# A change to a kernel

A Trainium2 kernel in Tile. Each change is traced through the code before it is run; then its result is given, and at the end why.

## The inputs

From the reference program:

~~~python
D_MODEL = 1024
BATCH = 1
SEQ = 256
DEPTH = 4
N_MIXERS = 3
BLOCK = 128
N_BUCKETS = 32
MAX_DISTANCE = 128
N_BIAS_CH = 16
DA_HEADS = 8
DA_QK_DIM = 64
DA_V_DIM = 2 * DA_QK_DIM
SB_HEADS = 16
SB_DIM = D_MODEL // SB_HEADS
SW_Q_HEADS = 16
SW_KV_HEADS = 4
SW_DIM = 64
SW_WINDOW = 128
D_FF = 2752
CONV_W = 3
EPS = 1e-6
NEG = -1e30
N_A = (DEPTH + 2) // 3
N_B = (DEPTH + 1) // 3
N_C = DEPTH // 3
DEPTH_2 = 1
D_MIX = D_MODEL
N_ATTN_HEADS = 8
ATTN_HEAD_DIM = 64
D_ATTN = N_ATTN_HEADS * ATTN_HEAD_DIM
D_POOL = D_MIX - D_ATTN
POOL_WINDOWS = (2, 4, 8, 16)
N_POOL_GROUPS = len(POOL_WINDOWS)
POOL_GROUP_DIM = D_POOL // N_POOL_GROUPS
D_IN = 3 * D_ATTN + D_POOL
MOBA_BLOCK = 256
MOBA_TOPK = 3
Q_CHUNK = 32
N_MEM = 256
XA_HEADS = 4
XA_HEAD_DIM = D_MODEL // XA_HEADS
D_FF_2 = 2816
MACARON_WEIGHT = 0.5
RMS_EPS = 1e-6
_drawn_inputs = setup_inputs
def setup_inputs(seed=0):
    out = dict(first_inputs(seed))
    for name, value in second_inputs(seed + 1).items():
        if name != "x":
            out[name + "_2"] = value
    return out
def setup_inputs(seed=0):
    import zlib
    import numpy as np
    out = dict(_drawn_inputs(seed))
    spreads = {}
    factors = {'sw_sinks': 4.658}
    for name, (base, spread) in spreads.items():
        noise = np.random.default_rng([zlib.crc32(name.encode()), seed]).standard_normal(out[name].shape)
        drawn = base * np.exp(spread * noise) if base else spread * noise
        out[name] = __import__('jax').numpy.asarray(drawn.astype(out[name].dtype))
    for name, factor in factors.items():
        out[name] = (out[name] * factor).astype(out[name].dtype)
    return out
~~~

## The kernel

This version passes the check below.

~~~python
import math
from contextlib import ExitStack, contextmanager
import numpy as np
import concourse.bacc as bacc
import concourse.bass as bass
import concourse.tile as tile
from concourse import bass_utils, mybir
F32 = mybir.dt.float32
F32R = mybir.dt.float32r
AF = mybir.ActivationFunctionType
OP = mybir.AluOpType
AX = mybir.AxisListType
PSUM = bass.MemoryType.PSUM
DRAM = bass.MemoryType.DRAM
ORDER = mybir.DependencyInfo(mybir.DependencyClass.NoSync, mybir.DependencyReason.DATA)
P = 128
T = 256
D = 1024
KT = 8
DEPTH = 4
D_FF = 2752
D_FF2 = 2816
NEG = -1e30
EPS = 1e-6
N_UNITS = 564
N_CHUNKS = N_UNITS // 2
GAINS = (
    ["attn_norm%d" % i for i in range(DEPTH)] + ["ffn_norm%d" % i for i in range(DEPTH)]
    + ["final_norm", "ffn1_pre_g_2", "ffn1_post_g_2", "mix_pre_g_2", "mix_post_g_2", "xa_pre_g_2",
       "mem_g_2", "xa_post_g_2", "ffn2_pre_g_2", "ffn2_post_g_2"]
)
GAIN_COL = {n: KT * i for i, n in enumerate(GAINS)}
CONV_COL = KT * len(GAINS)
N_UP = 43
SUBLN_COL = CONV_COL + DEPTH * 4 * N_UP
PSCALE_COL = SUBLN_COL + 2
SINK_COL = PSCALE_COL + 4
N_VEC = SINK_COL + 32
SW_HEADS = []
for _p in range(2):
    for _r in range(4):
        SW_HEADS.append((8 * _p + _r, 8 * _p + 4 + _r))
def up_cols(i):
    if i < 21:
        return [np.arange(128 * i, 128 * i + 128), np.arange(D_FF + 128 * i, D_FF + 128 * i + 128)]
    a = np.arange(128 * 21, D_FF)
    return [np.concatenate([a, D_FF + a])]
def t5_bucket(dist):
    d = np.maximum(dist, 0)
    large = 16 + (np.log(np.maximum(d, 1).astype(np.float32) / 16) / math.log(8.0) * 16).astype(np.int32)
    return np.where(d < 16, d, np.minimum(large, 31))
class Act:
    def __init__(self, h, l):
        self.h, self.l, self.done = h, l, set()
class Net:
    def __init__(self, tc, ctx, A):
        self.tc = tc
        self.nc = tc.nc
        self.A = A
        self.side = []
        self.silus = []
        pool = lambda n, b, **k: ctx.enter_context(tc.tile_pool(name=n, bufs=b, **k))
        self.const = pool("const", 1)
        self.res = pool("res", 1)
        self.stage = pool("stage", 4)
        self.wsp = pool("wsp", 5)
        self.tmp = pool("tmp", 2)
        self.pu = pool("pu", 3, space=PSUM)
        self.psd = pool("psd", 5, space=PSUM)
        self.dram = pool("dram", 1, space=DRAM)
        self.rec = []
        self.pos = 0
        self.n_dma = 0
        self.n_split = 0
        self.chunks = {}
        self.wunits = {}
        self.AHEAD = 3
        self.lo_engines = "V"
        self.lo_count = 0
        self.bt_bufs = 3
    def dma_to(self, c):
        while self.n_dma <= min(c, N_CHUNKS - 1):
            i = self.n_dma
            t = self.stage.tile([P, 2048], F32, tag="stage", name="stage")
            if i == 0:
                for q in range(4):
                    self.nc.sync.dma_start(out=t[:, q * 512:q * 512 + 512], in_=self.A["w"][i, :, q * 512:q * 512 + 512])
            else:
                self.nc.sync.dma_start(out=t, in_=self.A["w"][i])
            self.chunks[i] = t
            self.n_dma += 1
    def split_to(self, u):
        nc = self.nc
        while self.n_split <= min(u, N_UNITS - 1):
            i = self.n_split
            self.dma_to(i // 2 + 3)
            src = self.chunks[i // 2][:, (i % 2) * 1024:(i % 2) * 1024 + 1024]
            hi = self.wsp.tile([P, 1024], F32R, tag="whi", name="whi")
            lo = self.wsp.tile([P, 1024], F32R, tag="wlo", name="wlo")
            e = self.lo_engines[self.lo_count % len(self.lo_engines)]
            self.lo_count += 1
            eng = nc.gpsimd if e == "P" else nc.vector
            step = 512 if i < 2 else 1024
            for o in range(0, 1024, step):
                s = slice(o, o + step)
                nc.scalar.activation(hi[:, s], src[:, s], AF.Copy)
                eng.tensor_tensor(lo[:, s], src[:, s], hi[:, s].bitcast(F32), OP.subtract)
            self.wunits[i] = (hi, lo)
            self.n_split += 1
    def take(self, n=1):
        u, o = divmod(self.pos, 8)
        assert o + n <= 8
        if o == 4:
            self.split_to(u + self.AHEAD)
            self.wunits.pop(u - 1, None)
        self.pos += n
        hi, lo = self.wunits[u]
        return hi[:, o * 128:(o + n) * 128], lo[:, o * 128:(o + n) * 128]
    def wblock(self, name, idx, rows, cols):
        self.rec.append((name, idx, rows, cols))
        return self.take(1)
    def mm(self, out, lhsT, rhs, start, stop):
        self.nc.tensor.matmul(out, lhsT, rhs, start=start, stop=stop, skip_group_check=True)
    def fm(self, specs, act, kts, first=True, last=True, rows=None):
        ah, al = act.h, act.l
        for kt in kts:
            rw = rows[kt] if rows is not None else np.arange(128 * kt, 128 * kt + 128)
            n = len(rw)
            while kt not in act.done:
                self.tick(True)
            for out, name, idx, cols, clear in specs:
                hi, lo = self.wblock(name, idx, rw, cols)
                self.mm(out, hi[:n], ah[:n, kt], first and clear and kt == kts[0], False)
                self.mm(out, hi[:n], al[:n, kt], False, False)
                self.mm(out, lo[:n], ah[:n, kt], False, last and kt == kts[-1])
                self.tick()
    def tm(self, outs, name, idx, cols, act):
        ah, al = act.h, act.l
        for kt in range(KT):
            rw = np.arange(128 * kt, 128 * kt + 128)
            self.rec.append((name, idx, rw, cols[:128]))
            self.rec.append((name, idx, rw, cols[128:]))
            hi, lo = self.take(2)
            for t in range(2):
                ts = slice(128 * t, 128 * t + 128)
                self.mm(outs[t], ah[:, kt, ts], hi, kt == 0, False)
                self.mm(outs[t], al[:, kt, ts], hi, False, False)
                self.mm(outs[t], ah[:, kt, ts], lo, False, kt == KT - 1)
            self.tick()
    def spawn(self, gen, delay=0):
        self.side.append([self.pos + delay, gen])
    def tick(self, force=False):
        for item in list(self.side):
            if item in self.side and (force or item[0] <= self.pos):
                try:
                    item[0] = self.pos + next(item[1])
                except StopIteration:
                    self.side.remove(item)
    def drain(self):
        while self.side:
            self.tick(True)
    def ubank(self):
        return self.pu.tile([P, 512], F32, tag="u", name="u")
    def sbank(self):
        return self.psd.tile([P, 512], F32, tag="s", name="s")
    def gain(self, name, j):
        c = GAIN_COL[name] + j
        return self.vec[:, c:c + 1]
    def after(self, later, earlier):
        self.tc.add_manual_dep(later, earlier.name, ORDER, reason="activation table order")
    def pin(self):
        p = self.nc.scalar.preload_act_table_set("natural_log_exp_and_others").ins
        for i in self.silus:
            self.after(p, i)
        self.silus = []
        self.pinned = p
    def exp_ln(self, out, in_, func, **kw):
        i = self.nc.scalar.activation(out, in_, func, **kw).ins
        self.after(i, self.pinned)
    def silu(self, out, in_):
        i = self.nc.scalar.activation(out, in_, AF.Silu).ins
        self.after(i, self.pinned)
        self.silus.append(i)
    def new_act(self, tag="xt", pool=None):
        pool = pool or self.res
        h = pool.tile([P, KT, T], F32R, tag=tag + "h", name=tag + "h")
        l = pool.tile([P, KT, T], F32R, tag=tag + "l", name=tag + "l")
        return Act(h, l)
    def scaled_split(self, act, j, src, gcol):
        nc = self.nc
        h, l = act.h, act.l
        act.done.add(j)
        nc.scalar.activation(h[:, j], src, AF.Copy, scale=gcol)
        nc.vector.scalar_tensor_tensor(l[:, j], src, gcol, h[:, j].bitcast(F32), op0=OP.mult, op1=OP.subtract)
    def sumsq(self, j, src, n=KT, scale=None, key="ss"):
        nc = self.nc
        kw = {} if scale is None else {"scale": scale}
        if j == 0:
            self.acc = getattr(self, "acc", {})
            self.acc[key] = self.tmp.tile([P, T], F32, tag="acc" + key, name="acc" + key, bufs=1)
            nc.scalar.activation(self.acc[key], src, AF.Square, **kw)
            return
        sq = self.tmp.tile([P, T], F32, tag="sq", name="sq")
        nc.scalar.activation(sq, src, AF.Square, **kw)
        eng = nc.vector if j >= n - 2 or self.pos == 0 else nc.gpsimd
        eng.tensor_tensor(self.acc[key], self.acc[key], sq, OP.add)
    def ones_sum(self, acc):
        ps = self.sbank()
        self.mm(ps[:, :T], self.ones, acc, True, True)
        return ps[:, :T]
    def rsqrt_of(self, out, src, scale):
        nc = self.nc
        ln = self.tmp.tile([P, T], F32, tag="ln", name="ln", bufs=1)
        self.exp_ln(ln, src, AF.Ln, scale=scale, bias=self.eps)
        self.exp_ln(out, ln, AF.Exp, scale=-0.5)
    def norm_r(self, key="ss"):
        r = self.tmp.tile([P, T], F32, tag="r", name="r")
        self.rsqrt_of(r, self.ones_sum(self.acc[key]), 1.0 / D)
        return r
    def start_norm(self, f=None, tok=False, delay=10):
        self.r = self.rq = self.rtok = None
        def gen():
            self.r = self.norm_r()
            if f is not None:
                self.rq = self.tmp.tile([P, T], F32, tag="rq", name="rq", bufs=1)
                self.nc.scalar.activation(self.rq, self.r, AF.Copy, scale=f)
            yield 4
            if tok:
                self.rtok = self.tok_r(self.r)
        self.spawn(gen(), delay)
    def tok_r(self, r):
        ps = self.sbank()
        for t in range(2):
            self.nc.tensor.transpose(ps[:, 128 * t:128 * t + 128], r[:, 128 * t:128 * t + 128], self.ident)
        rt = self.tmp.tile([P, 2], F32, tag="rtok", name="rtok")
        self.nc.vector.tensor_copy(rt, ps[:, 0:T].rearrange("p (t c) -> p t c", t=2)[:, :, 0])
        return rt
    def feed(self, act, j, g):
        self.scaled_split(act, j, self.x[:, j], self.gain(g, j))
        self.sumsq(j, self.x[:, j])
    def out_proj(self, name, idx, act, rows, evac, order=tuple(range(KT))):
        cols = [np.arange(128 * c, 128 * c + 128) for c in range(KT)]
        banks = [self.ubank(), self.ubank()]
        at = lambda c: banks[c // 2][:, (c % 2) * T:(c % 2) * T + T]
        self.fm([(at(c), name, idx, cols[c], c % 2 == 0) for c in range(4)], act, order, rows=rows)
        self.drain()
        for c in range(4):
            evac(c, at(c))
        for c in range(4, KT):
            evac(c, self.unit(name, idx, cols[c], act, rows=rows))
    def residual_evac(self, act, g):
        def evac(c, ps):
            self.nc.vector.tensor_tensor(self.x[:, c], self.x[:, c], ps, OP.add)
            self.feed(act, c, g)
        return evac
    def scores(self, pool, qT, kT, khalf, bt, init):
        nc = self.nc
        s = pool.tile([P, 2, 384], F32, tag="s", name="s")
        mx = pool.tile([P, 4], F32, tag="mx", name="mx")
        ps = [self.sbank(), self.sbank()]
        for j in range(2):
            hs = slice(64 * j, 64 * j + 64)
            self.mm(ps[j][:, 0:128], qT[hs, 0:128], kT[hs, 0:128], True, True)
            self.mm(ps[j][:, 128:384], qT[hs, 128:256], kT[hs, 0:256], True, True)
        for j in range(2):
            for t in range(2):
                sl = slice(0, 128) if t == 0 else slice(128, 384)
                bs = slice(128, 256) if t == 0 else slice(0, 256)
                nc.vector.tensor_tensor_reduce(
                    s[:, j, sl], ps[j][:, sl], bt[:, j, bs], 1.0, init(j), OP.add, OP.max,
                    mx[:, 2 * j + t:2 * j + t + 1])
        nm = pool.tile([P, 4], F32, tag="nm", name="nm")
        sm = pool.tile([P, 4], F32, tag="sm", name="sm")
        nc.vector.tensor_scalar(nm, mx, -1.0, None, op0=OP.mult)
        for j in range(2):
            for t in range(2):
                sl = slice(0, 128) if t == 0 else slice(128, 384)
                c = 2 * j + t
                self.exp_ln(s[:, j, sl], s[:, j, sl], AF.Exp, bias=nm[:, c:c + 1],
                                     accum_out=sm[:, c:c + 1])
        return s, nm, sm
    def transposed(self, pool, a, ps):
        for i, o in ((0, 0), (1, 128), (2, 256)):
            self.nc.tensor.transpose(ps[:, o:o + 128], a[:, o:o + 128], self.ident)
    def load_bias(self, pool, kind, chans):
        bt = pool.tile([P, 2, 256], F32, tag="bt", name="bt", bufs=self.bt_bufs)
        c0, c1 = chans
        if kind == "alibi":
            self.nc.sync.dma_start(out=bt, in_=self.A["alibi"][c0:c0 + 2].rearrange("h p c -> p h c"))
            return bt
        first = self.rows_d[kind, c0]
        src = bass.AP(tensor=first.tensor, offset=first.offset + 127,
                      ap=[[383, P], [384 * P * (c1 - c0), 2], [1, 256]])
        self.nc.sync.dma_start(out=bt, in_=src)
        return bt
    def split_from(self, act, j, src):
        nc = self.nc
        h, l = act.h, act.l
        act.done.add(j)
        nc.scalar.activation(h[:, j], src, AF.Copy)
        nc.vector.tensor_tensor(l[:, j], src, h[:, j].bitcast(F32), OP.subtract)
    def da_head(self, pool, oT, h, slot, q, k, vget):
        nc = self.nc
        bt = self.bts.pop(h)
        s, nm, sm = self.scores(pool, q, k, None, bt, lambda j: -3e38)
        if h + 2 < 8:
            self.bts[h + 2] = self.load_bias(pool, 0, (2 * h + 4, 2 * h + 5))
        rs = pool.tile([P, 4], F32, tag="rs", name="rs")
        nc.vector.reciprocal(rs, sm)
        nc.vector.tensor_scalar(rs[:, 2:4], rs[:, 2:4], self.nlam[:, slot:slot + 1], None, op0=OP.mult)
        a = pool.tile([P, 384], F32, tag="a", name="a")
        for t in range(2):
            sl = slice(0, 128) if t == 0 else slice(128, 384)
            nc.vector.tensor_scalar(a[:, sl], s[:, 0, sl], rs[:, t:t + 1], None, op0=OP.mult)
            nc.vector.scalar_tensor_tensor(a[:, sl], s[:, 1, sl], rs[:, 2 + t:3 + t], a[:, sl],
                                           op0=OP.mult, op1=OP.add)
        yield 14
        ps = self.sbank()
        self.transposed(pool, a, ps)
        aT = pool.tile([P, 384], F32, tag="aT", name="aT")
        nc.scalar.activation(aT, ps[:, 0:384], AF.Copy)
        yield 3
        while vget(h) is None:
            yield 1
        v, vo = vget(h)
        po = self.sbank()
        o = po[:, 0:T]
        self.mm(o, v[:, 0, vo:vo + 128], aT[:, 0:256], True, False)
        self.mm(po[:, 128:256], v[:, 1, vo:vo + 128], aT[:, 256:384], False, True)
        sq = pool.tile([P, T], F32, tag="osq", name="osq")
        nc.scalar.activation(sq, o, AF.Square)
        yield 3
        ss = self.ones_sum(sq)
        ro = pool.tile([P, T], F32, tag="ro", name="ro")
        self.rsqrt_of(ro, ss, 1.0 / 128)
        f = pool.tile([P, T], F32, tag="of", name="of")
        nc.vector.scalar_tensor_tensor(f, o, self.subln[:, slot:slot + 1], ro, op0=OP.mult, op1=OP.mult)
        self.split_from(oT, h, f)
    def sb_block(self, pool, oT, b, q, k, vget):
        nc = self.nc
        zm = pool.tile([P, 2, 384], F32, tag="s", name="zm")
        e = pool.tile([P, 2, 384], F32, tag="e", name="e")
        sp = pool.tile([P, 2, 384], F32, tag="sp", name="sp")
        sh = pool.tile([P, 2, 384], F32R, tag="sh", name="sh")
        sl = pool.tile([P, 2, 384], F32R, tag="sl", name="sl")
        for j in range(2):
            hs = slice(64 * j, 64 * j + 64)
            ps = self.sbank()
            self.mm(ps[:, 0:256], k[hs, 0:128], q[hs, 0:256], True, True)
            self.mm(ps[:, 256:384], k[hs, 128:256], q[hs, 128:256], True, True)
            nc.vector.tensor_tensor(zm[:, j], ps[:, 0:384], self.sbmask, OP.add)
            nc.scalar.activation(e[:, j], zm[:, j], AF.Abs)
            self.exp_ln(e[:, j], e[:, j], AF.Exp, scale=-1.0)
            self.exp_ln(e[:, j], e[:, j], AF.Ln, bias=1.0)
            nc.vector.scalar_tensor_tensor(sp[:, j], zm[:, j], 0.0, e[:, j], op0=OP.max, op1=OP.add)
            nc.scalar.activation(sh[:, j], sp[:, j], AF.Copy)
            nc.vector.tensor_tensor(sl[:, j], sp[:, j], sh[:, j].bitcast(F32), OP.subtract)
        yield 24
        aT = pool.tile([P, 2, 384], F32, tag="aT2", name="aT2")
        c0 = self.sbank().rearrange("p (j q) -> p j q", j=2)
        c1 = self.sbank()[:, 0:256].rearrange("p (j q) -> p j q", j=2)
        for n, t in enumerate((sh, sl)):
            self.mm(c0, self.tri_r, t[:, :, 0:256], n == 0, False)
            self.mm(c0[:, :, 128:256], self.ones_r, t[:, :, 256:384], False, n == 1)
            self.mm(c1, self.tri_r, t[:, :, 256:384], n == 0, n == 1)
        nc.vector.tensor_tensor(aT[:, :, 0:256], zm[:, :, 0:256], c0, OP.subtract)
        nc.vector.tensor_tensor(aT[:, :, 256:384], zm[:, :, 256:384], c1, OP.subtract)
        self.exp_ln(aT, aT, AF.Exp)
        yield 6
        while vget(b) is None:
            yield 1
        self.pv_pair(oT, b, aT, vget(b), (0, 1))
    def pv_pair(self, oT, b, aT, vv, heads):
        v, vo = vv
        po = self.sbank()
        for j in range(2):
            vs = slice(vo + 64 * heads[j], vo + 64 * heads[j] + 64)
            hs = slice(64 * j, 64 * j + 64)
            self.mm(po[hs, 0:256], v[:, 0, vs], aT[:, j, 0:256], True, False)
            self.mm(po[hs, 128:256], v[:, 1, vs], aT[:, j, 256:384], False, True)
        self.split_from(oT, b, po[:, 0:T])
    def sm_block(self, pool, oT, b, q, k, vget, sinks, nxt):
        nc = self.nc
        bt = self.bts.pop(b)
        if sinks is None:
            init = lambda j: -3e38
        else:
            init = lambda j: sinks[:, 2 * j:2 * j + 1]
        s, nm, sm = self.scores(pool, q, k, None, bt, init)
        nxt(b)
        if sinks is not None:
            es = pool.tile([P, 4], F32, tag="es", name="es")
            nc.vector.tensor_tensor(es, sinks, nm, OP.add)
            self.exp_ln(es, es, AF.Exp)
            nc.vector.tensor_tensor(sm, sm, es, OP.add)
        rs = pool.tile([P, 4], F32, tag="rs", name="rs")
        nc.vector.reciprocal(rs, sm)
        for j in range(2):
            for t in range(2):
                sl = slice(0, 128) if t == 0 else slice(128, 384)
                nc.vector.tensor_scalar(s[:, j, sl], s[:, j, sl], rs[:, 2 * j + t:2 * j + t + 1], None, op0=OP.mult)
        yield 24
        aT = pool.tile([P, 2, 384], F32, tag="aT2", name="aT2")
        for j in range(2):
            ps = self.sbank()
            self.transposed(pool, s[:, j], ps)
            nc.scalar.activation(aT[:, j], ps[:, 0:384], AF.Copy)
        yield 3
        while vget(b) is None:
            yield 1
        self.pv_pair(oT, b, aT, vget(b), (0, 1))
    def scaled(self, pool, ps, r, tag, bufs=4):
        t = pool.tile([P, T], F32, tag=tag, name=tag, bufs=bufs)
        self.nc.vector.tensor_tensor(t, ps, r, OP.mult)
        return t
    def v_unit(self, pool, name, idx, c0, xt, bufs=2):
        bank = self.ubank()
        outs = [bank[:, 0:256], self.ubank()[:, 0:256]]
        self.tm(outs, name, idx, np.arange(c0, c0 + 256), xt)
        v = pool.tile([P, 2, 256], F32, tag="v", name="v", bufs=bufs)
        for t in range(2):
            self.nc.scalar.activation(v[:, t], outs[t], AF.Copy, scale=self.rtok[:, t:t + 1])
        return v
    def unit(self, name, idx, cols, act, kts=tuple(range(KT)), rows=None):
        u = self.ubank()
        self.fm([(u[:, :T], name, idx, cols, True)], act, kts, rows=rows)
        return u[:, :T]
    def units(self, name, idx, cols, act, kts=tuple(range(KT)), rows=None):
        us = [self.ubank()[:, :T] for _ in cols]
        self.fm([(u, name, idx, c, True) for u, c in zip(us, cols)], act, kts, rows=rows)
        return us
    def attn_layer(self, layer, xt):
        mixer, slot = layer % 3, layer // 3
        with ExitStack() as st:
            pool = st.enter_context(self.tc.tile_pool(name="attn%d" % layer, bufs=2))
            oT = self.new_act("o", st.enter_context(self.tc.tile_pool(name="attno%d" % layer, bufs=1)))
            name = ("da_w_qkv", "sb_w_qkv", "sw_w_qkv")[mixer]
            blk = lambda c: np.arange(c, c + 128)
            self.start_norm(0.125, True)
            if layer == 0:
                self.spawn(self.small_constants(), 10)
            vs = {}
            rows = None
            self.lo_engines = "VVP"
            if mixer == 2:
                self.bts = {b: self.load_bias(pool, 1, SW_HEADS[b]) for b in range(2)}
                vget = lambda b: vs.get(0) and (vs[0], 128 * (b // 4))
                def nxt(b):
                    if b + 2 < 8:
                        self.bts[b + 2] = self.load_bias(pool, 1, SW_HEADS[b + 2])
                def block(b, ps):
                    q = self.scaled(pool, ps, self.rq, "q")
                    sk = self.vec[:, SINK_COL + 4 * b:SINK_COL + 4 * b + 4]
                    self.spawn(self.sm_block(pool, oT, b, q, kk[b // 4], vget, sk, nxt), 2)
                rows = [np.concatenate([np.arange(64 * h, 64 * h + 64) for h in SW_HEADS[b]]) for b in range(8)]
                k0, k1, q0 = self.units(name, slot, [blk(D), blk(D + 128), rows[0]], xt)
                kk = [self.scaled(pool, k, self.r, "k%d" % i, 1) for i, k in enumerate((k0, k1))]
                block(0, q0)
                vs[0] = self.v_unit(pool, name, slot, D + 256, xt)
                for b in range(1, 8):
                    block(b, self.unit(name, slot, rows[b], xt))
            else:
                vget = lambda h: vs.get(h // 2) and (vs[h // 2], 128 * (h % 2))
                early = layer == 0
                if early:
                    vs[0] = self.v_unit(pool, name, slot, 2 * D, xt, 3)
                if mixer == 0:
                    self.bts = {h: self.load_bias(pool, 0, (2 * h, 2 * h + 1)) for h in range(2)}
                for h in range(8):
                    cols = [blk(128 * h), blk(D + 128 * h)]
                    if h == 0:
                        q, k = self.units(name, slot, cols, xt)
                        q = self.scaled(pool, q, self.rq, "q")
                        k = self.scaled(pool, k, self.r, "k")
                    else:
                        q = self.scaled(pool, self.unit(name, slot, cols[0], xt), self.rq, "q")
                        k = self.scaled(pool, self.unit(name, slot, cols[1], xt), self.r, "k")
                    if mixer == 0:
                        self.spawn(self.da_head(pool, oT, h, slot, q, k, vget), 2)
                    else:
                        self.spawn(self.sb_block(pool, oT, h, q, k, vget), 2)
                    if h % 2 and h // 2 not in vs:
                        vs[h // 2] = self.v_unit(pool, name, slot, 2 * D + 128 * (h - 1), xt, 3)
            xf = self.new_act()
            self.out_proj("w_o", layer, oT, rows, self.residual_evac(xf, "ffn_norm%d" % layer))
        return xf
    def ffn_layer(self, layer, xf, nxt):
        nc = self.nc
        name = "ffn_w_up"
        cv = lambda i, part, tap: self.vec[:, CONV_COL + ((layer * 4 + tap) * N_UP + 2 * i + part):][:, 0:1]
        with ExitStack() as st:
            pool = st.enter_context(self.tc.tile_pool(name="ffn%d" % layer, bufs=2))
            gp = st.enter_context(self.tc.tile_pool(name="ffng%d" % layer, bufs=1))
            gh = gp.tile([P, 22, T], F32R, tag="gh", name="gh")
            gl = gp.tile([P, 22, T], F32R, tag="gl", name="gl")
            ga = Act(gh, gl)
            ub = [gp.tile([P, 2, 258], F32, tag="ub%d" % i, name="ub%d" % i) for i in range(3)]
            for t in ub:
                nc.gpsimd.memset(t[:, :, 0:2], 0.0)
            self.lo_engines = "VP"
            self.start_norm(delay=12)
            order = [0, 21] + list(range(1, 21))
            lead = [up_cols(0), up_cols(21)]
            banks = [self.ubank(), self.ubank()]
            self.fm([(b[:, p * T:p * T + T], name, layer, cols, p == 0)
                     for b, parts in zip(banks, lead) for p, cols in enumerate(parts)], xf, range(KT))
            for n, i in enumerate(order):
                parts = up_cols(i)
                np_ = len(parts)
                if n < 2:
                    bank = banks[n]
                else:
                    bank = self.ubank()
                    for p, cols in enumerate(parts):
                        self.fm([(bank[:, p * T:p * T + T], name, layer, cols, True)], xf, range(KT))
                r = self.r
                u = ub[n % 3]
                nc.vector.tensor_tensor(
                    u[:, 0:np_, 2:258], bank[:, 0:np_ * T].rearrange("p (a t) -> p a t", t=T),
                    r.unsqueeze(1).to_broadcast([P, np_, T]), OP.mult)
                y = pool.tile([P, 2, T], F32, tag="y", name="y")
                for p in range(np_):
                    nc.scalar.activation(y[:, p], u[:, p, 2:258], AF.Identity, scale=cv(i, p, 2), bias=cv(i, p, 3))
                    for tap in (1, 0):
                        nc.vector.scalar_tensor_tensor(y[:, p], u[:, p, tap:tap + T], cv(i, p, tap), y[:, p],
                                                       op0=OP.mult, op1=OP.add)
                m = P if np_ == 2 else 64
                gs = pool.tile([P, T], F32, tag="gs", name="gs")
                self.silu(gs[:m], y[:m, 0])
                g = pool.tile([P, T], F32, tag="g", name="g")
                if np_ == 2:
                    nc.vector.tensor_tensor(g, gs, y[:, 1], OP.mult)
                else:
                    nc.scalar.activation(g[:64], y[64:128, 0], AF.Copy)
                    nc.vector.tensor_tensor(g[:64], gs[:64], g[:64], OP.mult)
                nc.scalar.activation(gh[:m, i], g[:m], AF.Copy)
                nc.vector.tensor_tensor(gl[:m, i], g[:m], gh[:m, i].bitcast(F32), OP.subtract)
            self.pin()
            xn = self.new_act()
            rows = [np.arange(128 * kt, min(128 * kt + 128, D_FF)) for kt in range(22)]
            self.lo_engines = "VVP"
            def after(c, ps):
                nc.vector.tensor_tensor(self.x[:, c], self.x[:, c], ps, OP.add)
                nxt(xn, c)
            self.down("ffn_w_down", layer, ga, order, after, rows)
        return xn
    def down(self, name, idx, act, order, after, rows=None):
        act.done.update(range(22))
        cols = [np.arange(128 * c, 128 * c + 128) for c in range(KT)]
        for c, u in enumerate(self.units(name, idx, cols[:2], act, order, rows)):
            after(c, u)
        for c in range(2, KT):
            after(c, self.unit(name, idx, cols[c], act, order, rows))
    def swiglu(self, tag, xt, rget, after):
        nc = self.nc
        with ExitStack() as st:
            pool = st.enter_context(self.tc.tile_pool(name=tag, bufs=2))
            gp = st.enter_context(self.tc.tile_pool(name=tag + "g", bufs=1))
            gh = gp.tile([P, 22, T], F32R, tag="gh", name="gh")
            gl = gp.tile([P, 22, T], F32R, tag="gl", name="gl")
            ga = Act(gh, gl)
            self.lo_engines = "VVP"
            rget()
            names = ["%s_%s_2" % (tag, w) for w in ("w_gate", "w_up")]
            blk = lambda i: np.arange(128 * i, 128 * i + 128)
            banks = [self.ubank(), self.ubank()]
            self.fm([(banks[i][:, p * T:p * T + T], names[p], 0, blk(i), p == 0) for i in range(2) for p in range(2)],
                    xt, range(KT))
            for i in range(22):
                if i < 2:
                    bank = banks[i]
                else:
                    bank = self.ubank()
                    for p in range(2):
                        self.fm([(bank[:, p * T:p * T + T], names[p], 0, blk(i), True)], xt, range(KT))
                r = self.r
                u = pool.tile([P, 2, T], F32, tag="u", name="u")
                nc.vector.tensor_tensor(u, bank.rearrange("p (a t) -> p a t", t=T),
                                        r.unsqueeze(1).to_broadcast([P, 2, T]), OP.mult)
                gs = pool.tile([P, T], F32, tag="gs", name="gs")
                self.silu(gs, u[:, 0])
                g = pool.tile([P, T], F32, tag="g", name="g")
                nc.vector.tensor_tensor(g, gs, u[:, 1], OP.mult)
                nc.scalar.activation(gh[:, i], g, AF.Copy)
                nc.vector.tensor_tensor(gl[:, i], g, gh[:, i].bitcast(F32), OP.subtract)
            self.pin()
            self.down(tag + "_w_down_2", 0, ga, range(22), after)
    def post_evac(self, gcol):
        def after(c, ps):
            self.nc.scalar.activation(self.f[:, c], ps, AF.Copy, scale=gcol(c))
            self.sumsq(c, ps, key="post")
        return after
    def post_apply(self, act, g):
        nc = self.nc
        r = self.norm_r("post")
        yield 2
        for c in range(KT):
            eng = nc.gpsimd if c % 2 else nc.vector
            eng.tensor_tensor(self.f[:, c], self.f[:, c], r, OP.mult)
            nc.vector.tensor_tensor(self.x[:, c], self.x[:, c], self.f[:, c], OP.add)
            self.feed(act, c, g)
            yield 4
    def finish(self, out):
        nc = self.nc
        r = self.norm_r("post")
        for c in range(KT):
            eng = nc.gpsimd if c % 3 == 2 else nc.vector
            eng.tensor_tensor(self.f[:, c], self.f[:, c], r, OP.mult)
            eng.tensor_tensor(self.x[:, c], self.x[:, c], self.f[:, c], OP.add)
            nc.sync.dma_start(out=out[:, c], in_=self.x[:, c])
    def mem_units(self, n0, n1):
        nc = self.nc
        for n in range(n0, n1):
            if n < 8:
                if n == 0:
                    def rmem():
                        self.rmem = self.norm_r("mem")
                        yield 6
                        self.rmtok = self.tok_r(self.rmem)
                    self.spawn(rmem(), 0)
                ps = self.unit("xa_wkv_2", 0, np.arange(128 * n, 128 * n + 128), self.mt)
                nc.vector.tensor_tensor(self.mK[:, n], ps, self.rmem, OP.mult)
            elif n % 2 == 0:
                i = (n - 8) // 2
                outs = [self.ubank()[:, 0:256], self.ubank()[:, 0:256]]
                self.tm(outs, "xa_wkv_2", 0, np.arange(D + 256 * i, D + 256 * i + 256), self.mt)
                for t in range(2):
                    nc.scalar.activation(self.mV[:, t, 256 * i:256 * i + 256], outs[t], AF.Copy,
                                         scale=self.rmtok[:, t:t + 1])
    def pool_group(self, pool, oT, g, ps):
        nc = self.nc
        p = pool.tile([P, 272], F32, tag="pp", name="pp")
        nc.gpsimd.memset(p[:, 0:16], 0.0)
        nc.vector.tensor_tensor(p[:, 16:272], ps, self.r, OP.mult)
        ic = pool.tile([P, T], F32, tag="ic", name="ic", bufs=1)
        nc.sync.dma_start(out=ic, in_=self.A["invcnt"][g])
        yield 1
        src = p
        for i in range(g + 1):
            sh = 1 << i
            dst = pool.tile([P, 272], F32, tag="ps%d" % (i % 2), name="ps%d" % (i % 2), bufs=1)
            nc.gpsimd.memset(dst[:, 0:sh], 0.0)
            nc.gpsimd.tensor_tensor(dst[:, sh:272], src[:, sh:272], src[:, 0:272 - sh], OP.add)
            src = dst
        d = pool.tile([P, T], F32, tag="pd", name="pd", bufs=1)
        nc.gpsimd.tensor_tensor(d, src[:, 16:272], ic, OP.mult)
        nc.gpsimd.tensor_tensor(d, d, p[:, 16:272], OP.subtract)
        yield 12
        b = self.sbank()
        y = b[:, :T]
        self.mm(y, self.pool_w[:, g], d, True, True)
        self.scaled_split(oT, 4 + g, y, self.vec[:, PSCALE_COL + g:PSCALE_COL + g + 1])
    def mix(self, xt, pool, oT):
        self.bt_bufs = 2
        self.lo_engines = "VVP"
        self.bts = {b: self.load_bias(pool, "alibi", (2 * b, 2 * b + 1)) for b in range(2)}
        vs = {}
        vget = lambda b: vs.get(b // 2) and (vs[b // 2], 128 * (b % 2))
        def nxt(b):
            if b + 2 < 4:
                self.bts[b + 2] = self.load_bias(pool, "alibi", (2 * b + 4, 2 * b + 5))
        for b in range(4):
            c = np.arange(128 * b, 128 * b + 128)
            if b == 0:
                self.start_norm(0.125, True)
                p, q, k = self.units("w_in_2", 0, [1536 + c, c, 512 + c], xt)
                self.spawn(self.pool_group(pool, oT, b, p))
                q = self.scaled(pool, q, self.rq, "q", 3)
                k = self.scaled(pool, k, self.r, "k", 3)
            else:
                self.spawn(self.pool_group(pool, oT, b, self.unit("w_in_2", 0, 1536 + c, xt)))
                q = self.scaled(pool, self.unit("w_in_2", 0, c, xt), self.rq, "q", 3)
                k = self.scaled(pool, self.unit("w_in_2", 0, 512 + c, xt), self.r, "k", 3)
            self.spawn(self.sm_block(pool, oT, b, q, k, vget, None, nxt), 2)
            if b % 2:
                vs[b // 2] = self.v_unit(pool, "w_in_2", 0, 1024 + 128 * (b - 1), xt, bufs=2)
    def xa_head(self, pool, oT, h, q):
        nc = self.nc
        ps = self.sbank()
        for t in range(2):
            for kt in range(2):
                self.mm(ps[:, 256 * t:256 * t + 256], q[kt][:, 128 * t:128 * t + 128], self.mK[:, 2 * h + kt],
                        kt == 0, kt == 1)
        mx = pool.tile([P, 4], F32, tag="mx", name="mx")
        sm = pool.tile([P, 4], F32, tag="sm", name="sm")
        rs = pool.tile([P, 4], F32, tag="rs", name="rs")
        s = pool.tile([P, 2, 256], F32, tag="s", name="s")
        nc.vector.tensor_reduce(mx[:, 0:2], ps.rearrange("p (t m) -> p t m", t=2), AX.X, OP.max)
        nc.vector.tensor_scalar(mx[:, 2:4], mx[:, 0:2], -1.0, None, op0=OP.mult)
        for t in range(2):
            self.exp_ln(s[:, t], ps[:, 256 * t:256 * t + 256], AF.Exp, bias=mx[:, 2 + t:3 + t],
                                 accum_out=sm[:, t:t + 1])
        nc.vector.reciprocal(rs[:, 0:2], sm[:, 0:2])
        for t in range(2):
            nc.vector.tensor_scalar(s[:, t], s[:, t], rs[:, t:t + 1], None, op0=OP.mult)
        yield 10
        pt = self.sbank()
        for kt in range(2):
            for t in range(2):
                nc.tensor.transpose(pt[:, 256 * kt + 128 * t:256 * kt + 128 * t + 128],
                                    s[:, t, 128 * kt:128 * kt + 128], self.ident)
        aT = pool.tile([P, 2, 256], F32, tag="aT2", name="aT2")
        nc.scalar.activation(aT, pt.rearrange("p (k q) -> p k q", k=2), AF.Copy)
        yield 3
        po = self.sbank()
        for e in range(2):
            for kt in range(2):
                self.mm(po[:, 256 * e:256 * e + 256], self.mV[:, kt, 256 * h + 128 * e:256 * h + 128 * e + 128],
                        aT[:, kt], kt == 0, kt == 1)
        h_, l_ = oT.h, oT.l
        oT.done.update((2 * h, 2 * h + 1))
        nc.scalar.activation(h_[:, 2 * h:2 * h + 2], po.rearrange("p (e q) -> p e q", e=2), AF.Copy)
        nc.vector.tensor_tensor(l_[:, 2 * h:2 * h + 2], po.rearrange("p (e q) -> p e q", e=2),
                                h_[:, 2 * h:2 * h + 2].bitcast(F32), OP.subtract)
    def xa(self, xt, pool, oT):
        self.lo_engines = "VVP"
        self.start_norm(1.0 / 16)
        blk = lambda n: np.arange(128 * n, 128 * n + 128)
        for h in range(4):
            ps = self.units("xa_wq_2", 0, [blk(2 * h), blk(2 * h + 1)], xt)
            q = [self.scaled(pool, p, self.rq, "q", 5) for p in ps]
            self.spawn(self.xa_head(pool, oT, h, q), 2)
    def prelude(self, small):
        nc, A, c = self.nc, self.A, self.const
        tile_ = lambda n, s, d=F32: c.tile(s, d, name=n)
        self.x = self.res.tile([P, KT, T], F32, name="x")
        self.vec = tile_("vec", [P, N_VEC])
        self.rb = small.tile([32, 16], F32, name="rb")
        self.oh = small.tile([32, 384], F32, name="oh")
        self.mk = small.tile([16, 2, 384], F32, name="mk")
        self.rv = small.tile([16, 2, 384], F32, name="rv")
        self.lamt = small.tile([P, 4, 2, 64], F32, name="lamt")
        self.lprod = small.tile([P, 4, 64], F32, name="lprod")
        self.tri = small.tile([P, P], F32, name="tri")
        self.ident = tile_("ident", [P, P])
        self.ones = tile_("ones", [P, P])
        self.ones_r = tile_("ones_r", [P, P], F32R)
        self.tri_r = tile_("tri_r", [P, P], F32R)
        self.eps = tile_("eps", [P, 1])
        self.sbmask = tile_("sbmask", [P, 384])
        self.pool_w = tile_("pool_w", [P, 4, P])
        self.nlam = tile_("nlam", [P, 2])
        self.subln = tile_("subln", [P, 2])
        self.ghalf = tile_("ghalf", [P, 2, KT])
        self.gfin = tile_("gfin", [P, KT])
        nc.scalar.dma_start(out=self.vec[:, :CONV_COL], in_=A["vec"][:, :CONV_COL])
        self.dma_to(0)
        for t, n in ((self.rb, "rel_bias"), (self.oh, "onehot"), (self.mk, "bmask"), (self.ident, "ident")):
            nc.gpsimd.dma_start(out=t, in_=A[n])
        for j in range(0, KT, 2):
            nc.scalar.dma_start(out=self.x[:, j:j + 2], in_=A["xT"][:, j:j + 2])
        self.dma_to(1)
        self.pin()
        nc.vector.memset(self.ones, 1.0)
        nc.vector.memset(self.eps, EPS)
        xt = self.new_act()
        self.scaled_split(xt, 0, self.x[:, 0], self.gain("attn_norm0", 0))
        self.split_to(0)
        self.bias_rows()
        for j in range(1, KT):
            self.scaled_split(xt, j, self.x[:, j], self.gain("attn_norm0", j))
            if j in (3, 5, 7):
                self.split_to(j // 2)
        for j in range(KT):
            self.sumsq(j, self.x[:, j])
        self.dma_to(3)
        return xt
    def bias_rows(self):
        nc = self.nc
        pb = self.sbank()
        self.mm(pb[:16, 0:384], self.rb, self.oh, True, True)
        self.rows_d = self.dram.tile([2, 16, P, 384], F32, name="rows_d")
        for n in range(2):
            nc.vector.tensor_tensor(self.rv[:, n], pb[:16, 0:384], self.mk[:, n], OP.add)
            for c0, c1 in ((0, 4), (4, 16)) if n == 0 else ((0, 16),):
                src = self.rv[c0:c1, n].unsqueeze(1).to_broadcast([c1 - c0, P, 384])
                nc.gpsimd.dma_start(out=self.rows_d[n, c0:c1], in_=src)
    def small_constants(self):
        nc, A = self.nc, self.A
        for t, n in ((self.lamt, "lam"), (self.tri, "tri"), (self.sbmask, "sbmask"), (self.pool_w, "pool_w")):
            nc.gpsimd.dma_start(out=t, in_=A[n])
        nc.gpsimd.dma_start(out=self.vec[:, CONV_COL:], in_=A["vec"][:, CONV_COL:])
        yield 10
        nc.vector.tensor_copy(self.ones_r, self.ones)
        nc.vector.tensor_copy(self.tri_r, self.tri)
        lam, pr = self.lamt, self.lprod
        nc.vector.tensor_tensor(pr, lam[:, :, 0], lam[:, :, 1], OP.mult)
        ls = self.tmp.tile([P, 4], F32, tag="ls", name="ls", bufs=1)
        nc.vector.tensor_reduce(ls, pr, AX.X, OP.add)
        self.exp_ln(ls, ls, AF.Exp)
        col = lambda g: self.vec[:, GAIN_COL[g]:GAIN_COL[g] + KT]
        for s in range(2):
            li = 0.8 - 0.6 * math.exp(-0.3 * (3 * s))
            nl = self.nlam[:, s:s + 1]
            nc.vector.tensor_tensor(nl, ls[:, 2 * s + 1:2 * s + 2], ls[:, 2 * s:2 * s + 1], OP.subtract)
            nc.vector.tensor_scalar(nl, nl, -li, None, op0=OP.add)
            nc.vector.tensor_scalar(self.subln[:, s:s + 1], self.vec[:, SUBLN_COL + s:SUBLN_COL + s + 1], 1.0 - li,
                                    None, op0=OP.mult)
        for n, g in enumerate(("ffn1_post_g_2", "ffn2_post_g_2")):
            nc.vector.tensor_scalar(self.ghalf[:, n], col(g), 0.5, None, op0=OP.mult)
        nc.vector.tensor_tensor(self.gfin, col("final_norm"), col("ffn1_pre_g_2"), OP.mult)
        yield 1
    def final_feed(self, act, j):
        x = self.x[:, j]
        self.scaled_split(act, j, x, self.gfin[:, j:j + 1])
        self.sumsq(j, x)
        self.sumsq(j, x, scale=self.gain("final_norm", j), key="fin")
    def start_final(self):
        self.r = None
        self.spawn(self.final_r(), 10)
    def final_r(self):
        nc = self.nc
        r = self.norm_r()
        ss = self.ones_sum(self.acc["fin"])
        t = self.tmp.tile([P, T], F32, tag="fin", name="fin", bufs=1)
        nc.vector.tensor_tensor(t, ss, r, OP.mult)
        nc.vector.tensor_tensor(t, t, r, OP.mult)
        rr = self.tmp.tile([P, T], F32, tag="rr", name="rr", bufs=1)
        self.rsqrt_of(rr, t, 1.0 / D)
        nc.vector.tensor_tensor(rr, rr, r, OP.mult)
        self.r = rr
        for j in range(KT):
            yield 8
            nc.vector.scalar_tensor_tensor(self.x[:, j], self.x[:, j], self.gain("final_norm", j), r,
                                           op0=OP.mult, op1=OP.mult)
    def run(self, out):
        pe_order = lambda: self.tc.manual_schedule(engines={mybir.EngineType.PE})
        with self.tc.tile_pool(name="small", bufs=1) as small:
            with self.tc.manual_schedule():
                xt = self.prelude(small)
            with pe_order():
                xf = self.attn_layer(0, xt)
        with pe_order():
            self.body(xf, out)
    def body(self, xf, out):
        nc = self.nc
        def nxt_of(layer):
            if layer + 1 < DEPTH:
                return lambda act, c: self.feed(act, c, "attn_norm%d" % (layer + 1))
            return self.final_feed
        xt = self.ffn_layer(0, xf, nxt_of(0))
        for layer in range(1, DEPTH):
            xf = self.attn_layer(layer, xt)
            xt = self.ffn_layer(layer, xf, nxt_of(layer))
        with ExitStack() as st:
            b2 = st.enter_context(self.tc.tile_pool(name="b2", bufs=1))
            self.f = b2.tile([P, KT, T], F32, name="f")
            mp = st.enter_context(self.tc.tile_pool(name="mt", bufs=1))
            self.mt = self.new_act("mt", mp)
            def load_mem():
                for j in range(KT):
                    m = mp.tile([P, T], F32, tag="mem", name="mem", bufs=2)
                    nc.sync.dma_start(out=m, in_=self.A["memT"][:, j])
                    yield 8
                    self.scaled_split(self.mt, j, m, self.gain("mem_g_2", j))
                    self.sumsq(j, m, key="mem")
                    yield 8
            self.spawn(load_mem(), 30)
            self.swiglu("ffn1", xt, self.start_final, self.post_evac(lambda c: self.ghalf[:, 0, c:c + 1]))
            with ExitStack() as s2:
                kv = s2.enter_context(self.tc.tile_pool(name="kv", bufs=1))
                self.mK = kv.tile([P, KT, T], F32, name="mK")
                self.mV = kv.tile([P, 2, D], F32, name="mV")
                xm = self.new_act()
                self.spawn(self.post_apply(xm, "mix_pre_g_2"), 7)
                self.mem_units(0, 8)
                self.drain()
                oT = self.new_act("o", kv)
                with self.tc.tile_pool(name="mix", bufs=2) as pool:
                    self.mix(xm, pool, oT)
                    self.out_proj("w_out_2", 0, oT, None,
                                  self.post_evac(lambda c: self.gain("mix_post_g_2", c)), (0, 1, 4, 5, 6, 7, 2, 3))
                xx = self.new_act()
                self.spawn(self.post_apply(xx, "xa_pre_g_2"), 9)
                self.mem_units(8, 16)
                self.drain()
                oT = self.new_act("o", kv)
                with self.tc.tile_pool(name="xa", bufs=2) as pool:
                    self.xa(xx, pool, oT)
                    self.out_proj("xa_wo_2", 0, oT, None, self.post_evac(lambda c: self.gain("xa_post_g_2", c)))
            xl = self.new_act()
            self.spawn(self.post_apply(xl, "ffn2_pre_g_2"))
            self.drain()
            self.swiglu("ffn2", xl, self.start_norm, self.post_evac(lambda c: self.ghalf[:, 1, c:c + 1]))
            self.finish(out)
        assert self.pos == N_UNITS * 8, self.pos
def constants():
    f = np.float32
    m = np.arange(384)
    dist = 255 - m
    onehot = np.zeros((32, 384), f)
    onehot[t5_bucket(dist), m] = 1.0
    causal = np.where((dist >= 0) & (m < 383), 0.0, NEG).astype(f)
    window = np.where((dist >= 0) & (dist < 128), 0.0, NEG).astype(f)
    bmask = np.ascontiguousarray(np.broadcast_to(np.stack([causal, window]), (16, 2, 384)))
    i = np.arange(P)[:, None]
    c = np.arange(256)[None, :]
    dt = 128 + i - c
    slopes = (2.0 ** (-8.0 * np.arange(1, 9) / 8)).astype(f)
    alibi = np.where(dt >= 0, -(slopes[:, None, None] * dt.astype(f)), f(NEG)).astype(f)
    k = np.arange(P)[:, None]
    q = np.arange(256)[None, :]
    sbmask = np.concatenate([np.where(k < q, 0.0, NEG), np.where(128 + k < q[:, 128:], 0.0, NEG)], axis=1).astype(f)
    tri = (np.arange(P)[:, None] >= np.arange(P)[None, :]).astype(f)
    cnt = np.stack([np.minimum(np.arange(256) + 1, w) for w in (2, 4, 8, 16)]).astype(f)
    invcnt = np.ascontiguousarray(np.broadcast_to((f(1.0) / cnt)[:, None], (4, P, 256)))
    return {"ident": np.eye(P, dtype=f), "onehot": onehot, "bmask": bmask, "alibi": alibi, "sbmask": sbmask,
            "tri": tri, "invcnt": invcnt}
def feature_major(a):
    return np.ascontiguousarray(a.reshape(T, KT, P).transpose(2, 1, 0))
def kernel(**inputs):
    inputs = {n: np.asarray(a) for n, a in inputs.items()}
    f = np.float32
    arrays = constants()
    arrays["xT"] = feature_major(inputs["x"])
    arrays["memT"] = feature_major(inputs["mem_2"])
    arrays["rel_bias"] = inputs["rel_bias"]
    arrays["lam"] = np.ascontiguousarray(np.broadcast_to(inputs["da_lambda"].reshape(1, 4, 2, 64), (P, 4, 2, 64)))
    arrays["pool_w"] = np.ascontiguousarray(inputs["pool_w_2"][0].transpose(1, 0, 2))
    vec = np.zeros((P, N_VEC), f)
    for n in GAINS:
        if n[:-1] in ("attn_norm", "ffn_norm"):
            g = inputs[n[:-1]][int(n[-1])]
        else:
            g = inputs[n].reshape(D)
        vec[:, GAIN_COL[n]:GAIN_COL[n] + KT] = g.reshape(KT, P).T
    for layer in range(DEPTH):
        for i in range(22):
            for p, cols in enumerate(up_cols(i)):
                for tap in range(4):
                    src = inputs["ffn_conv_w"][layer, tap] if tap < 3 else inputs["ffn_conv_b"][layer]
                    vec[:, CONV_COL + (layer * 4 + tap) * N_UP + 2 * i + p] = src[cols]
    vec[:, SUBLN_COL:SUBLN_COL + 2] = inputs["da_subln"].T
    vec[:, PSCALE_COL:PSCALE_COL + 4] = inputs["pool_scale_2"].reshape(4, P).T
    for b in range(8):
        for j in range(2):
            vec[:, SINK_COL + 4 * b + 2 * j:SINK_COL + 4 * b + 2 * j + 2] = inputs["sw_sinks"][0, SW_HEADS[b][j]]
    arrays["vec"] = vec
    nc = bacc.Bacc("TRN2", target_bir_lowering=False, num_devices=1)
    A = {}
    for n, a in arrays.items():
        A[n] = nc.dram_tensor(n, a.shape, F32, kind="ExternalInput").ap()
    A["w"] = nc.dram_tensor("w", (N_CHUNKS, P, 2048), F32, kind="ExternalInput").ap()
    out = nc.dram_tensor("outT", (P, KT, T), F32, kind="ExternalOutput").ap()
    with tile.TileContext(nc) as tc, ExitStack() as ctx:
        net = Net(tc, ctx, A)
        net.run(out)
    w = np.zeros((N_CHUNKS, P, 2048), f)
    for n, (name, idx, rows, cols) in enumerate(net.rec):
        c, o = divmod(n, 16)
        src = inputs[name][idx]
        w[c, :len(rows), o * 128:o * 128 + 128] = src[rows][:, cols] if len(rows) < 128 or rows[-1] - rows[0] != 127 \
            else src[rows[0]:rows[0] + 128][:, cols]
    arrays["w"] = w
    names = [n for n in arrays]
    r = bass_utils.run_bass_kernel_spmd(nc, [{n: arrays[n] for n in names}], core_ids=[0])
    o = r.results[0]["outT"]
    return np.ascontiguousarray(o.transpose(2, 1, 0).reshape(1, T, D))
~~~

## The check

Each version is built for the chip and then run in the instruction-level simulator with its race detector on. The run must end, and the outputs must be finite and agree with the reference within bounds. A version can fail by a data race, a semaphore race, a deadlock, NaN or inf, wrong values, a read of memory that it has not written, or a refusal by the build. The simulator fills memory that was never written with NaN and refuses most reads of bytes that still belong to an earlier tile. Tile gives a tile its slot at its first write; tiles of one tag take their slots in the order in which the code first writes them, while other ready work may be reordered; a deadlock over slots is found when the kernel is built.

## Change 1, to the kernel above

~~~diff
--- before.py
+++ after.py
@@ -411,7 +411,7 @@
         self.pv_pair(oT, b, aT, vget(b), (0, 1))
     def scaled(self, pool, ps, r, tag, bufs=4):
         t = pool.tile([P, T], F32, tag=tag, name=tag, bufs=bufs)
-        self.nc.vector.tensor_tensor(t, ps, r, OP.mult)
+        self.scaled_ins = self.nc.vector.tensor_tensor(t, ps, r, OP.mult).ins
         return t
     def v_unit(self, pool, name, idx, c0, xt, bufs=2):
         bank = self.ubank()
@@ -438,7 +438,7 @@
             blk = lambda c: np.arange(c, c + 128)
             self.start_norm(0.125, True)
             if layer == 0:
-                self.spawn(self.small_constants(), 10)
+                self.spawn(self.small_constants(), 12)
             vs = {}
             rows = None
             self.lo_engines = "VVP"
@@ -774,17 +774,17 @@
             nc.vector.tensor_tensor(self.rv[:, n], pb[:16, 0:384], self.mk[:, n], OP.add)
             for c0, c1 in ((0, 4), (4, 16)) if n == 0 else ((0, 16),):
                 src = self.rv[c0:c1, n].unsqueeze(1).to_broadcast([c1 - c0, P, 384])
-                nc.gpsimd.dma_start(out=self.rows_d[n, c0:c1], in_=src)
+                self.rows_dma = nc.gpsimd.dma_start(out=self.rows_d[n, c0:c1], in_=src).ins
     def small_constants(self):
         nc, A = self.nc, self.A
         for t, n in ((self.lamt, "lam"), (self.tri, "tri"), (self.sbmask, "sbmask"), (self.pool_w, "pool_w")):
-            nc.gpsimd.dma_start(out=t, in_=A[n])
-        nc.gpsimd.dma_start(out=self.vec[:, CONV_COL:], in_=A["vec"][:, CONV_COL:])
-        yield 10
-        nc.vector.tensor_copy(self.ones_r, self.ones)
-        nc.vector.tensor_copy(self.tri_r, self.tri)
+            self.after(nc.gpsimd.dma_start(out=t, in_=A[n]).ins, self.rows_dma)
+        self.after(nc.gpsimd.dma_start(out=self.vec[:, CONV_COL:], in_=A["vec"][:, CONV_COL:]).ins, self.rows_dma)
+        yield 21
         lam, pr = self.lamt, self.lprod
-        nc.vector.tensor_tensor(pr, lam[:, :, 0], lam[:, :, 1], OP.mult)
+        for i in (nc.vector.tensor_copy(self.ones_r, self.ones), nc.vector.tensor_copy(self.tri_r, self.tri),
+                  nc.vector.tensor_tensor(pr, lam[:, :, 0], lam[:, :, 1], OP.mult)):
+            self.after(i.ins, self.scaled_ins)
         ls = self.tmp.tile([P, 4], F32, tag="ls", name="ls", bufs=1)
         nc.vector.tensor_reduce(ls, pr, AX.X, OP.add)
         self.exp_ln(ls, ls, AF.Exp)
@@ -797,7 +797,7 @@
             nc.vector.tensor_scalar(self.subln[:, s:s + 1], self.vec[:, SUBLN_COL + s:SUBLN_COL + s + 1], 1.0 - li,
                                     None, op0=OP.mult)
         for n, g in enumerate(("ffn1_post_g_2", "ffn2_post_g_2")):
-            nc.vector.tensor_scalar(self.ghalf[:, n], col(g), 0.5, None, op0=OP.mult)
+            nc.gpsimd.tensor_scalar(self.ghalf[:, n], col(g), 0.5, None, op0=OP.mult)
         nc.vector.tensor_tensor(self.gfin, col("final_norm"), col("ffn1_pre_g_2"), OP.mult)
         yield 1
     def final_feed(self, act, j):
~~~

### Trace

1. The diff in order.
   - `scaled` keeps its VectorE multiply as `self.scaled_ins`. Tag, shape and bufs are unchanged.
   - Layer 0 spawns `small_constants` with delay 12 instead of 10.
   - `bias_rows` keeps the last `rows_d` DMA as `self.rows_dma`.
   - `small_constants` puts an ORDER edge from `self.rows_dma` to its five gpsimd DMAs (`lamt`, `tri`, `sbmask`, `pool_w`, `vec[:, CONV_COL:]`).
   - Its first yield is 21 instead of 10.
   - The writes of `ones_r`, `tri_r` and `pr` get an ORDER edge from `self.scaled_ins`.
   - The two `ghalf` multiplies move from VectorE to gpsimd.
   - No PSUM bank, pool tag or tile shape changes.

2. Does `self.scaled_ins` exist when the generator resumes? The prelude takes no weight block, so `pos` is 0 when layer 0 begins. The spawned items are [10, norm] and [12, small_constants]. `early` is true, so `v_unit` runs first; its `tm` calls `take(2)` and then `tick()` eight times. At pos 10 the norm generator sets `self.r` and `self.rq` and yields 4, so it is due at 14. At pos 12 `small_constants` issues its DMAs and yields 21, so it is due at 33. At pos 14 `rtok` is made. `tm` ends at pos 16, and the v evacuation reads an `rtok` that is already written.

3. Head 0 then calls `self.units` with two column sets over eight kts: 16 blocks, one tick each, pos 16 to 32. The generator due at 33 does not run inside that loop. The next lines are `q = self.scaled(...)` and `k = self.scaled(...)`, which set `self.scaled_ins`, last to the k multiply. `da_head` 0 is spawned at 32 + 2 = 34. Head 1's first block brings pos to 33, and its tick resumes `small_constants`. The attribute exists by one block's margin. A forced tick could break the count, but `fm` forces only `while kt not in act.done`, and the prelude's `scaled_split` added kts 0 to 7 to that set. `drain` comes only in `out_proj`. The name is bound in time.

4. Is `nlam` written before its first reader? The question matters because a read traced first would be a read of memory that was never written. At pos 33 the generator traces the `ls` reduce, the Exp, and both `nlam` and `subln` columns, then yields 1. At pos 34 the list order is `small_constants` (which finishes) and then `da_head` 0. The latter reads `self.nlam[:, slot:slot + 1]` in its first section and `self.subln` in its last. Both reads are traced after the writes, so the tracked read-after-write dependencies cover them. The margin is again one block, and it holds.

5. Other readers of the delayed tiles. `ones_r`, `tri_r` and `sbmask` are first used in `sb_block`, which runs for mixer 1, layer 1. `pool_w` and the PSCALE column are read in `pool_group`. The conv columns of `vec` are read by `cv` in `ffn_layer(0, ...)`, after all of attention layer 0. `SUBLN_COL` is read at pos 33, after the DMA traced at pos 12. `self.tri` and `self.lamt` are read only in the second section. Every reader follows its writer.

6. Lifetime of the small pool. `lamt`, `lprod` and `tri` live in `small`, which closes after `attn_layer(0, xt)` returns. The generator is finished at pos 34, while the head loop is still running. The delay does not carry an access past the close.

7. Can the edges form a cycle? `scaled_ins` here is head 0's k multiply, which waits for the qk matmuls of pos 16 to 32 and for `self.r`. Neither depends on `ones_r`, `tri_r`, `pr` or `nlam`. PE is held in program order, and the matmuls of `da_head` 0 come after those of head 0's projections. The chain k multiply, `pr`, `ls`, Exp, `nlam`, softmax combination of head 0 points only forward. The u banks of head 0 are freed by the q and k multiplies, which stand ahead of the held instructions. The `ls` tag has bufs=1 and one user. No wait turns back.

8. The DMA edges: `self.rows_dma` is the n == 1 DMA, issued from gpsimd, and the five later DMAs are also issued from gpsimd. The Trainium skill ("DMA: Bandwidth & Descriptors") says two DMAs on one queue are not ordered in completion, so a NoSync edge must not stand for data. Is data shared? `rows_dma` reads `rv` and writes `rows_d`. The later ones write `lamt`, `tri`, `sbmask`, `pool_w` and the upper part of `vec`, all separate tiles in bufs=1 pools under different names. Nothing overlaps, and issue order is all that is needed. `load_bias` reads `rows_d` through an AP built on its tensor, as before; none of its lines move.

9. The VectorE edges share no data either. The k multiply reads a u bank and `self.r` and writes tag `k`; the three later instructions touch `ones`, `tri`, `lamt` and their own outputs. Waits on the DMAs of `tri` and `lamt` come from tile tracking and remain. The edge also crosses no engine: both ends are on VectorE. The edge from the prelude's DMA crosses from one scheduling block to another, just as `exp_ln` does with `self.pinned`, set in the prelude.

10. Is gpsimd legal for `ghalf`? Input is `vec[:, GAIN_COL...]`, F32 in SBUF, output is `ghalf[:, n]` [128, 8] in SBUF, with an immediate 0.5. The skill's rule on GpSimd is that it cannot touch PSUM; neither operand is there. Each core works its own 16 partitions, and no cross-partition read occurs. The source columns lie below CONV_COL and arrive through the scalar-queue DMA of the prelude. Halving is exact in fp32. The first reader is `post_evac` in swiglu ffn1, on ScalarE, a tracked cross-engine read. The neighbour `gfin` stays on VectorE and reads other gain columns of `vec`, which nobody rewrites.

11. Forecast weighed. No fault is found. The riskiest new access is the read of `self.scaled_ins` at pos 33, closed by head 0's `k = self.scaled(...)` at pos 32. Next is `da_head` reading `nlam` at pos 34, closed by the list order and the tick at 33. The ORDER edges point forward on one engine and replace no data dependency. The version should pass, with the builder's handling of an ORDER edge on a DMA as the small remaining doubt.

Verdict before the run: it passes the check (chance of passing: 93 in 100).

### Result

The version passed the check.

## Why change 1 passed

A near version read memory that it had not written, or went out of bounds:

~~~text
RuntimeError: Attempt to read data for sbuf tensor nlam_99 (id: 22) accessed memory that's uninitialized
~~~

From that version to this one:

~~~diff
--- before.py
+++ after.py
@@ -439,5 +439,5 @@
             self.start_norm(0.125, True)
             if layer == 0:
-                self.spawn(self.small_constants(), 34)
+                self.spawn(self.small_constants(), 12)
             vs = {}
             rows = None
@@ -781,5 +781,5 @@
             self.after(nc.gpsimd.dma_start(out=t, in_=A[n]).ins, self.rows_dma)
         self.after(nc.gpsimd.dma_start(out=self.vec[:, CONV_COL:], in_=A["vec"][:, CONV_COL:]).ins, self.rows_dma)
-        yield 20
+        yield 21
         lam, pr = self.lamt, self.lprod
         for i in (nc.vector.tensor_copy(self.ones_r, self.ones), nc.vector.tensor_copy(self.tri_r, self.tri),
~~~

The weak point is where `small_constants` resumes in the traced program. Its second section must come after `self.scaled_ins` is set and before `da_head` 0 reads `self.nlam[:, slot:slot + 1]`. `self.spawn(self.small_constants(), 12)` runs the first section at pos 12 and `yield 21` makes the second due at 33. Head 0's two multiplies are traced at pos 32. `da_head` 0, spawned with delay 2, is due at 34. The second section therefore writes `nlam` at 33, before the read is traced.

The near version has delay 34 and `yield 20`. Its first section runs at pos 34, ahead of `da_head` 0 in the list, and the section that writes `nlam` is due only at 54. `da_head` 0 is traced at 34 and reads `nlam` with no earlier write, which is what the message about `nlam_99` reports. The deciding rule comes from the code and the message: a dependency ties a read only to a write already traced, and the scheduler does not supply a later one. The gpsimd `ghalf` multiplies use SBUF operands only, as the Trainium skill page on GPSIMD requires, and the ORDER edges run forward.

On a chip. No chip run of this version is shown, and a pass in the simulator leaves that open.

The trace in hindsight. The forecast was right. Steps 3 and 4 decided it: 12 + 21 = 33, with the multiplies traced at 32 and `da_head` 0 at 34, all confirmed on recount. Step 3 says "`drain` comes only in `out_proj`"; `body` also calls `self.drain()` three times, though all of them come after layer 0. Step 4 says "The margin is again one block"; a second section due at 34 would also precede `da_head` 0 through list order, so the first failing value is 35 (not run). The result settles the doubt in step 11 about an ORDER edge on a DMA: the builder accepted it. No step rested on left-out lines.

To carry over. When a change moves a generator's spawn delay or yield, add the positions up and check that each section that writes a tile is traced before the first reader's section, and after any attribute it uses is set.
